# A change to a kernel

A Trainium2 kernel in raw Bass. Each change is traced through the code before it is run; then its result is given, and at the end why.

## The inputs

From the reference program:

~~~python
D_MODEL = 1024
BATCH = 1
SEQ = 512
DEPTH = 2
N_A_LAYERS = DEPTH // 2
N_B_LAYERS = DEPTH - N_A_LAYERS
HEAD_DIM = 64
MIX_WIDTH = D_MODEL
MEM_HEADS = 4
MEM_WIDTH = MEM_HEADS * HEAD_DIM
MAIN_WIDTH = MIX_WIDTH - MEM_WIDTH
CHUNK = 128
A_GROUPS = 6
A_GROUP_DIM = MAIN_WIDTH // A_GROUPS
FOX_HEADS = MAIN_WIDTH // HEAD_DIM
Q_BLOCK = 128
N_MEM = 256
D_FF = -(-8 * D_MODEL // (3 * 256)) * 256
RMS_EPS = 1e-6
LN_EPS = 1e-5
FORGET_BIAS = 4.0
DEPTH_2 = 1
GRID_W = 64
CTX_LEN = 256
RWKV_WIDTH = 512
RWKV_HEAD = 64
RWKV_HEADS = RWKV_WIDTH // RWKV_HEAD
DECAY_LORA = 32
AAA_LORA = 32
GATE_LORA = 96
DIFF_WIDTH = D_MODEL - RWKV_WIDTH
DIFF_HEAD = 64
DIFF_HEADS = DIFF_WIDTH // (2 * DIFF_HEAD)
D_FF_2 = 2816
CONV_W = 3
ROPE_THETA = 10000.0
NORM_EPS = 1e-6
LN_X_EPS = 64e-5
SUBLN_EPS = 1e-5
ATTN_SCALE = DIFF_HEAD ** -0.5
RWKV_COLS = 3 * RWKV_WIDTH + DECAY_LORA + AAA_LORA + GATE_LORA
DIFF_QK = DIFF_HEADS * 2 * DIFF_HEAD
DIFF_V = DIFF_HEADS * 2 * DIFF_HEAD
def setup_inputs(seed=0):
    out = dict(first_inputs(seed))
    for name, value in second_inputs(seed + 1).items():
        if name != "x":
            out[name + "_2"] = value
    return out
def setup_inputs(seed=0):
    import zlib
    import numpy as np
    out = dict(_drawn_inputs(seed))
    spreads = {}
    factors = {'ln_mem': 5.145,
     'ln_v_b': 5.96,
     'b_forget': 28.248,
     'b_mod_2': 3.492,
     'g_pre_mix_2': 6.924,
     'g_post_mix_2': 8.0,
     'g_pre_ffn_2': 5.818,
     'g_post_ffn_2': 8.0,
     'w2_fwd_2': 43.373,
     'a0_fwd_2': 8.0,
     'a2_fwd_2': 5.32,
     'w2_bwd_2': 41.506,
     'a0_bwd_2': 8.0,
     'a2_bwd_2': 5.351,
     'k_a_2': 2.724,
     'r_k_2': 3.559,
     'ln_x_w_2': 200.0,
     'ln_x_b_2': 200.0,
     'lam_q1_2': 8.0,
     'lam_k1_2': 8.0,
     'lam_q2_2': 39.027,
     'lam_k2_2': 8.0,
     'subln_w_2': 200.0,
     'ffn_conv_b_2': 8.0,
     'ln_shared': 5.384,
     'c_ctx_2': 2.803,
     'w0_fwd_2': 6.923,
     'w0_bwd_2': 6.378,
     'k_k_2': 44.321}
    for name, (base, spread) in spreads.items():
        noise = np.random.default_rng([zlib.crc32(name.encode()), seed]).standard_normal(out[name].shape)
        drawn = base * np.exp(spread * noise) if base else spread * noise
        out[name] = jnp.asarray(drawn.astype(out[name].dtype))
    for name, factor in factors.items():
        out[name] = (out[name] * factor).astype(out[name].dtype)
    return out
~~~

## The kernel

This version passes the check below. Parts that the changes do not touch are left out, as marked.

~~~python
from contextlib import ExitStack
import numpy as np
import concourse.bass as bass
from concourse import mybir
F32 = mybir.dt.float32
ALU = mybir.AluOpType
ACT = mybir.ActivationFunctionType
AX_X = mybir.AxisListType.X
P = 128
D = 1024
KD = D // P
S = 512
# ... lines 13 to 17 left out
HEAD = 64
# ... lines 19 to 30 left out
O_MOD = O_CST + 512
O_SML = O_MOD + 256
# ... lines 33 to 50 left out
        self.eng, self.sem, self.count, self.per, self.i, self.k = eng, sem, 0, 0, None, 0
# ... lines 52 to 60 left out
        self.i, self.per, self.k = i, per, 0
# ... lines 62 to 65 left out
class Stream:
    def __init__(self, k, eng):
        self.k, self.eng, self.n, self.i, self.per = k, eng, 0, None, 0
    def enter(self, i, per):
        assert per % SLOTS == 0
        self.i, self.per, self.start = i, per, self.n
# ... lines 72 to 82 left out
    def take(self, kc, cols):
        n = self.n
        need = 16 * (n // SLOTS + 1)
        if self.i is not None:
            need = self.i * (16 * (self.per // SLOTS)) + need
        self.eng.wait_ge(self.k.tile_landed[n % SLOTS], need)
        self.n += 1
        return self.k.slot(n % SLOTS, kc, cols)
# ... lines 91 to 108 left out
    M = k.M
# ... lines 110 to 112 left out
def other_turns(k):
    M = k.M
    out = []
    for off, dst in ((A_MTOK, O_MEM), (A_CTOK, O_CTX)):
        tokens = view(M, off, 2, D)
        for f in range(0, KD, 2):
            out.append(([tokens[:, t, g * P:(g + 1) * P] for g in (f, f + 1) for t in range(2)],
                        M[:, dst + f * NM:dst + (f + 2) * NM]))
    return out
def load_rows(k, eng, which):
    rows = view(k.M, A_ROWS, 4, P)
    eng.wait_ge(k.rows_clear, 1)
    for n, (t, r, cnt, c0, width, src) in enumerate(k.row_sources.values()):
        if n % 2 == which:
            eng.dma_start(rows[r:r + cnt, t, c0:c0 + width], src).then_inc(k.rows_in, 16)
def turn_tensor(k, pe, bank, blocks):
    for j, b in enumerate(blocks):
        mm = pe.transpose(bank[:, j * P:(j + 1) * P], b, k.ident)
    mm.then_inc(k.turned, 1)
def input_phase(k, norm):
    def sync(k, sp):
        M, a = k.M, k.a
# ... lines 135 to 139 left out
    def tensor(k, pe):
        pe.wait_ge(k.const_in, 16)
        for n, (blocks, _) in enumerate(input_turns(k)):
# ... lines 143 to 151 left out
    def vector(k, dve):
        dve.memset(k.eps, RMS_EPS)
        dve.memset(view(k.M, A_ROWS, 512), 0.0).then_inc(k.rows_clear, 1)
        for n, (_, dst) in enumerate(input_turns(k)):
# ... lines 156 to 166 left out
    return Phase("input_norm", sync=sync, tensor=tensor, vector=vector, scalar=scalar)
# ... lines 168 to 177 left out
        self.before, k.outs = k.outs, k.outs + KD * len(outs)
# ... lines 179 to 222 left out
    return mm
def spread_columns(k, pe, out, root):
    for t in range(4):
        mm = pe.matmul(out[:, t * P:(t + 1) * P], k.ident[:, 32 * t:32 * t + 1].broadcast_to([P, P]), root, start=True, stop=True)
# ... lines 227 to 232 stand in the diff
                ("scale", 6), ("scale", 7), ("add", 7))
TMP_BANK, POST_BANK, PRE_BANK, SUM_BANK = 0, 1, 6, 7
class PostNorm:
    def __init__(self, k, src, gain, scratch):
# ... lines 237 to 240 left out
        self.sums, self.rstd = k.bank[SUM_BANK][:, 0:P], k.bank[POST_BANK]
# ... lines 242 to 263 left out
def root_scalar(k, act, j):
    act.wait_ge(j.summed, j.nth + 1)
    act.activation(j.root, j.sums, ACT.Sqrt, bias=k.eps).then_inc(j.rooted, 1)
# ... lines 267 to 296 left out
def update_pool(k, pool, j):
    for n, c in enumerate(POOL_CHUNKS):
# ... lines 299 to 307 left out
    def __init__(self, k, src, outs, scratch, post=None):
        self.src, self.outs, self.post = src, outs, post
        self.sq, self.root = view(k.M, scratch, SQUARES, S), view(k.M, scratch + SQUARES * S, P)
        self.sums, self.rstd = k.bank[SUM_BANK][:, P:2 * P], k.bank[PRE_BANK]
        self.before, k.outs = k.outs, k.outs + KD * len(outs)
# ... lines 313 to 344 left out
class Phase:
    soft = False
    first_scalar = None
    def __init__(self, name, sync=None, tensor=None, vector=None, scalar=None, pool=None):
        self.name, self.sync, self.tensor, self.vector, self.scalar, self.pool = name, sync, tensor, vector, scalar, pool
    def steps(self, engine):
        step = {"sync": self.sync, "tensor": self.tensor, "vector": self.vector, "scalar": self.scalar, "pool": self.pool}[engine]
        return step if isinstance(step, list) else [step] if step else []
    def done(self, engine):
        return [step for step in self.steps(engine) if step]
def block_feature(pe, bank, w, c0, m, rhs, kc, k0=0, start=True, stop=True):
# ... lines 356 to 358 left out
def settle(k, pe, phase):
    for other, s in k.phase_end.items():
        if other != "tensor":
            pe.wait_ge(s, k.phase_index[phase] + 1)
class Lead:
    def __init__(self, phase, norm):
        self.phase, self.norm = phase.name, norm
        phase.soft = True
    def block(self, k, pe, bank, w, rhs, settled=True):
# ... lines 368 to 371 left out
        if settled:
            settle(k, pe, self.phase)
# ... lines 374 to 377 left out
def build(nc, a, out, stop=None, consts=None):
    k = Kit()
    k.a = a
    with ExitStack() as ctx:
        k.M = ctx.enter_context(nc.sbuf_tensor("sbuf", [P, WORDS], F32))
        k.psum = ctx.enter_context(nc.psum_tensor("psum", [P, 8 * 512], F32))
        k.bank = [k.psum[:, 512 * i:512 * (i + 1)] for i in range(8)]
# ... lines 385 to 389 left out
        M = k.M
# ... lines 391 to 400 left out
        k.turned, k.turn_read, k.out_sent, k.half_done = sem("turned"), sem("turn_read"), sem("out_sent"), sem("half_done")
        k.dve_steps, k.act_steps = sem("dve_steps"), sem("act_steps")
        k.norms, k.sums, k.posts, k.outs = 0, 0, 0, 0
# ... lines 404 to 409 left out
        k.eps = M[:, O_SML + 204:O_SML + 205]
# ... lines 411 to 445 left out
        def _(sp):
# ... lines 447 to 451 left out
        def _(pe):
# ... lines 453 to 458 left out
        def _(dve):
# ... lines 460 to 465 left out
        def _(act):
# ... lines 467 to 472 left out
        def _(pool):
# ... lines 474 to 501 left out
def norm_phase(k, name, pre, post, fills=None):
# ... lines 503 to 536 left out
    return Phase(name, sync=fills.sync if fills else None, tensor=tensor, scalar=scalar, vector=vector, pool=pool)
# ... lines 538 to 544 left out
    j.sth, k.sums = k.sums, k.sums + 1
    return j
def mem_projection(k, L):
# ... lines 548 to 567 left out
    return Phase(f"mem_projection{L}", sync=sync, tensor=[keys, values, None], vector=vector)
def beside(phase, other, at_step):
    steps = phase.done("tensor")
    steps[at_step:at_step] = other.done("tensor")
    def each(name, parts):
        return (lambda k, eng: [step(k, eng) for step in parts]) if parts else None
    return Phase(phase.name, sync=each("sync", other.done("sync") + phase.done("sync")), tensor=steps,
                 vector=each("vector", phase.done("vector") + other.done("vector")),
                 scalar=each("scalar", phase.done("scalar") + other.done("scalar")), pool=phase.pool)
# ... lines 577 to 579 left out
def input_projection_a(k, aside, lead):
    t0 = k.plan
    k.plan += 7
    M = k.M
# ... lines 584 to 586 left out
    read = k.sem("in_a_read")
# ... lines 588 to 596 left out
    def sync(k, sp):
# ... lines 598 to 602 left out
        for n, name in enumerate(("ln_v_g", "ln_v_b")):
# ... lines 604 to 611 left out
    def tensor(k, pe):
        for h in range(4):
            if h % 2 == 0:
                wt = k.pe_stream.take(KD, 256)
# ... lines 616 to 625 left out
        for u in range(len(units)):
            for p in SEVEN_ORDER:
                n = SEVEN_ORDER.index(p)
                if u == 0 and n < 4:
                    pe.wait_ge(read, n + 1)
# ... lines 631 to 633 left out
            k.pe_stream.n += 1
# ... lines 635 to 659 left out
    def scalar(k, act):
# ... lines 661 to 663 left out
        for h in range(4):
# ... lines 665 to 669 left out
            act.activation(U[:, h, :], k.bank[h], ACT.Gelu_apprx_tanh).then_inc(read, 1)
# ... lines 671 to 677 left out
    return Phase("input_projection_a", sync=sync, tensor=tensor, scalar=scalar, vector=vector)
def spatial_prepare(k):
    M = k.M
    V, WS, BC = view(M, A_V, 4, MAIN), view(M, A_WS, 12, P), view(M, A_BC, 3, MAIN)
    turned, st = k.sem("ws_turned"), k.sem("v_stats")
    stats, mv = view(M, O_SML, 4, 12), view(M, O_SML + 48, 4, 2)
# ... lines 684 to 712 left out
        act.activation(mv[:, :, 1:2], mv[:, :, 1:2], ACT.Sqrt).then_inc(rooted, 1)
    return Phase("spatial_prepare", tensor=tensor, vector=vector, scalar=scalar)
def spatial_gate(k):
    M = k.M
    V, WS, BC, U, MIX = (view(M, A_V, 4, MAIN), view(M, A_WS, 12, P), view(M, A_BC, 3, MAIN), view(M, A_B, 6, S),
                         view(M, A_MIX, KD, S))
    mixed, read = k.sem("spatial_mixed"), k.sem("spatial_read")
    def tensor(k, pe):
        for g in range(6):
            if g >= 4:
                pe.wait_ge(read, g - 3)
            for c in range(4):
                mm = pe.matmul(k.bank[g % 4][:, c * P:(c + 1) * P], V[:, c, g * P:(g + 1) * P], WS[:, 6 + g, :],
                               start=True, stop=True)
            mm.then_inc(mixed, 1)
    def vector(k, dve):
        for g in range(6):
            dve.wait_ge(mixed, g + 1)
            bias = BC[:, 2:3, g * P:(g + 1) * P].broadcast_to([P, 4, P])
            ins = dve.tensor_tensor(MIX[:, g, :].rearrange("p (c t) -> p c t", c=4),
                                    k.bank[g % 4][:, :].rearrange("p (c t) -> p c t", c=4), bias, ALU.add)
            ins.then_inc(read, 1)
            dve.wait_ge(read, g + 1)
            dve.tensor_tensor(MIX[:, g, :], MIX[:, g, :], U[:, g, :], ALU.mult)
    return Phase("spatial_gate", tensor=tensor, vector=vector)
ATTENTION_SIGNALS = ("scored", "maxed", "raised", "ready", "turned", "copied", "halved", "valued", "inverted", "spread",
                     "spread_read", "taken")
def attention_output(k, L, w, post):
    M = k.M
    if k.attention is None:
        k.attention = {x: k.sem(f"attention_{x}") for x in ATTENTION_SIGNALS}
        k.attention_count = {x: 0 for x in ATTENTION_SIGNALS}
    scored, maxed, raised, _, turned, copied, halved, valued, inverted, spread, spread_read, taken = (
        k.attention[x] for x in ATTENTION_SIGNALS)
    fox = 6 if L else 0
    factor = 1.0 if L else HEAD ** -0.5
    pairs = fox + 2
    units = [(c, i) for c in range(pairs) for i in range(4)]
    N, NF = 4 * pairs, 4 * fox
    u0, c0, f0 = k.attention_count["copied"], k.attention_count["valued"], k.attention_count["halved"]
    for x, n in (("scored", 2 * N), ("maxed", 2 * N), ("raised", 2 * N), ("turned", 2 * N), ("copied", N), ("halved", NF),
# ... lines 754 to 761 left out
    read, r0 = k.out_read, KD * (post.nth // 2)
# ... lines 763 to 767 left out
    top, total, scale = view(M, O_SML, 4), view(M, O_SML + 4, 4, 4), view(M, O_SML + 20, 4, 4)
    half = lambda h: slice(64 * h, 64 * h + 64)
    keys = lambda n: P * (units[n][1] + 1) if n < NF else NM
    bank_of = lambda b: k.bank[b if b < 6 else b - 6]
    def score(n, h):
        return (k.bank[2 * ((n + 1) % 2) + h] if n < NF else k.bank[4 + h])[:, :keys(n)]
    def raised_rows(n, h):
        return PR[:, 2 * (n % 2) + h, :keys(n)]
    def turned_keys(n, h):
        return k.bank[4 + h][:, :keys(n)] if n < NF else k.bank[6][:, NM * h:NM * h + NM]
    def weights(c, h, j):
        return PT[:, c % 2, 4 * h + j, :] if c < fox else PTM[:, c - fox, 2 * h + j, :]
    def value(c, h, j):
        head = 2 * (c if c < fox else c - fox) + h
        return (V if c < fox else VM)[:, j, head * HEAD:(head + 1) * HEAD]
    product_bank = lambda c: k.bank[6 if c < fox else 7]
    spread_bank = lambda c: k.bank[7 if c < fox else 6]
    out = lambda c: MIX[:, c if c < fox else 6 + c - fox, :]
    def sync(k, sp):
        load_columns(k, w, 0, D)
    def scores(pe, n):
        c, i = units[n]
        if n < NF:
            if n >= 2:
                pe.wait_ge(raised, by_head(n - 2, 1))
        elif n > NF:
            pe.wait_ge(raised, by_head(n - 1, 1))
        elif fox:
            pe.wait_ge(copied, by_unit(n - 1))
            pe.wait_ge(halved, f0 + n)
        for h in range(2):
            rows = half(h)
            q, key = (Q[rows, c, i * P:(i + 1) * P], K[rows, c, :keys(n)]) if n < NF else \
                (QM[rows, c - fox, i * P:(i + 1) * P], KM[rows, c - fox, :])
            mm = pe.matmul(score(n, h), q, key, start=True, stop=n >= NF)
            if n >= NF:
                mm.then_inc(scored, 1)
        if n >= NF:
            return
        if n == 0:
            pe.wait_ge(k.bf_in, 32)
        for h in range(2):
            rows = slice(64 * h, 64 * h + 12)
            head = 64 * h + 2 * c + h
            pe.matmul(score(n, h), k.ident[rows, head:head + 1].broadcast_to([12, P]), NEGC[rows, :keys(n)], start=False, stop=False)
        for h in range(2):
            pe.matmul(score(n, h)[:, i * P:], k.ident, k.causal, start=False, stop=True).then_inc(scored, 1)
    def turns(pe, n):
        c, i = units[n]
        if n >= NF:
            if n % 4 == 0 and c > fox:
                pe.wait_ge(spread_read, by_pair(c - 1))
            elif n > NF:
                pe.wait_ge(copied, by_unit(n - 1))
            elif fox:
                pe.wait_ge(taken, by_pair(c - 1))
        for h in range(2):
            pe.wait_ge(raised, by_head(n, h))
            if 1 <= n < NF:
# ... lines 827 to 830 left out
    def values(pe, c):
        pe.wait_ge(copied, by_unit(4 * c + 3))
        if c < fox:
            pe.wait_ge(halved, f0 + 4 * c + 4)
        if c == fox and fox:
# ... lines 836 to 838 left out
        n = 4 if c < fox else 2
        for j in range(n):
            q0 = j * P if c < fox else 0
# ... lines 842 to 845 left out
        if 1 <= c < fox:
# ... lines 847 to 852 left out
    def tensor(k, pe):
        tiles = {}
        def block(b, q):
            if q == 0 and b % 2 == 0:
                tiles[b // 2] = k.pe_stream.take(KD, 256)
            if q == 0 and b >= 6:
                pe.wait_ge(read, r0 + b - 5)
            if b == 0 and (q >= 6 or fox):
                pe.wait_ge(taken, by_pair(q - 6 + fox if q >= 6 else q))
            mm = pe.matmul(bank_of(b), tiles[b // 2][:, q, (b % 2) * P:(b % 2) * P + P], MIX[:, q, :], start=q == 0, stop=q == KD - 1)
            if q == KD - 1:
                mm.then_inc(k.half_done, 1)
        early = iter([(b, q) for q in range(6) for b in range(4)])
        def fill(n):
# ... lines 867 to 874 stand in the diff
            if n < NF:
                if n % 4 == 0 and c >= 1:
                    values(pe, c - 1)
                if n + 1 == NF:
                    fill(2)
                    values(pe, c)
                    scores(pe, NF)
                    fill(1)
            elif n % 4 == 3 and c < pairs - 1:
                fill(1)
                values(pe, c)
                fill(2)
            elif n < N - 1:
                fill(3)
        fill(24)
# ... lines 890 to 900 left out
    def vector(k, dve):
# ... lines 902 to 920 left out
        def take(c):
            dve.wait_ge(spread_read, by_pair(c))
            dve.wait_ge(valued, by_pair(c))
            dve.tensor_tensor(out(c), product_bank(c), SP[:, c % 2, :], ALU.mult).then_inc(taken, 1)
        for n in range(N):
            c, i = units[n]
            maximum(n)
            if 1 <= n < NF:
                copy(n - 1)
            if i == 0 and c >= 1 and n != NF:
                invert(c - 1)
            if n + 1 == NF:
                copy(n)
                invert(c)
            if i == 2 and c >= 1 and not (fox and c == fox):
                take(c - 1)
            elif fox and n == NF:
                take(c - 1)
        invert(pairs - 1)
        take(pairs - 1)
        for b in range(KD):
            dve.wait_ge(k.half_done, 2 * t0 + b + 1)
            dve.tensor_copy(Y[:, b, :], bank_of(b)).then_inc(read, 1)
            if b >= 1:
                post_add_vector(k, dve, post, b - 1)
    def scalar(k, act):
        def power(n):
            c, i = units[n]
            for h in range(2):
# ... lines 950 to 953 left out
                act.activation(raised_rows(n, h), score(n, h), ACT.Exp, bias=top[:, u:u + 1], scale=factor,
                               accum_out=total[:, 2 * (c % 2) + h, i:i + 1]).then_inc(raised, 1)
        def copy(n):
            c, i = units[n]
            act.wait_ge(turned, by_head(n, 0 if n < NF else 1))
            if c < fox:
# ... lines 960 to 962 left out
            else:
                if fox:
                    act.wait_ge(valued, by_pair(fox - 2))
                dst, src = PTM[:, c - fox, :, i * P:(i + 1) * P], k.bank[6]
            act.activation(dst, src.rearrange("p (j q) -> p j q", q=P), ACT.Copy).then_inc(copied, 1)
        def read_spread(c):
            act.wait_ge(spread, by_pair(c))
# ... lines 970 to 975 stand in the diff
            if n >= 1 and n != NF:
                copy(n - 1)
            if n < NF and i == 1 and c >= 1:
                read_spread(c - 1)
            elif n + 1 == NF:
                copy(n)
                read_spread(c)
            elif n > NF and i == 0:
                read_spread(c - 1)
        copy(N - 1)
        read_spread(pairs - 1)
        load_root_table(k, act)
        for b in range(KD):
            act.wait_ge(read, r0 + b + 1)
            post_square_scalar(k, act, post, b, Y[:, b, :])
    return Phase(f"attention_output{L}", sync=sync, tensor=tensor, vector=vector, scalar=scalar)
# ... lines 992 to 999 left out
        self.S, self.CP = view(k.M, scratch, 2, 2, 512), view(k.M, copies, 3, N2)
# ... lines 1001 to 1091 left out
    def __init__(self, tile, x, turned, inputs, out, by_token=False):
        self.tile, self.inputs, self.out, self.by_token = tile, inputs, out, by_token
        self.x = (x[:, 0:4, 0:N2], x[:, 0:4, N2:S], x[:, 4:8, 0:N2], x[:, 4:8, N2:S])
        self.turned = [turned[:, n, :, :] for n in range(4)]
def input_projection_b(k, lead):
    t0 = k.plan
    k.plan += 11
    M = k.M
# ... lines 1100 to 1104 left out
    read, logged = k.sem("in_b_read"), k.sem("forget_logged")
# ... lines 1106 to 1124 left out
    def tensor(k, pe):
        for h in range(4):
            if h % 2 == 0:
                wt = k.pe_stream.take(KD, 256)
# ... lines 1129 to 1134 left out
        for u in range(len(units)):
            for p in SEVEN_ORDER:
                if u == 0 and SEVEN_ORDER.index(p) < 4:
                    pe.wait_ge(read, SEVEN_ORDER.index(p) + 1)
# ... lines 1139 to 1143 left out
    def scalar(k, act):
        for h in range(4):
            act.wait_ge(k.half_done, 2 * t0 + h + 1)
            act.activation(K[:, h, :], k.bank[h], ACT.Copy).then_inc(read, 1)
        for u in range(len(units)):
            seven.copy(act, u)
            if u == FORGET + 1:
                act.wait_ge(k.half_done, 2 * (t0 + 7))
                act.activation(Z, k.bank[7][0:12, :], ACT.Copy).then_inc(read, 1)
# ... lines 1153 to 1157 left out
    def vector(k, dve):
        seven.input_sums(dve, 0)
        seven.weight_sums(dve, 0)
        for u in range(len(units)):
# ... lines 1162 to 1170 left out
            if u == FORGET + 1:
                dve.wait_ge(k.bf_in, 16)
                dve.wait_ge(read, 5)
# ... lines 1174 to 1213 left out
def ffn_up(k, name, nth, w1, w2, c1, c2, lead, conv=None, aside=None):
    t0 = k.plan
    k.plan += 2 * UNITS
    M, s, gate = k.M, k.up, 1 if conv else 0
# ... lines 1218 to 1293 left out
    def scalar(k, act):
        for u in range(UNITS):
# ... lines 1296 to 1298 left out
            for n, (b, c) in enumerate(((1, "c21"), (0, "c12"))):
                act.wait_ge(s["added"], added(u, c, gate))
                act.activation(TG[:, b, :], TG[:, b, :], ACT.Silu).then_inc(s["gated"], 1)
    def conv_scalar(k, act):
        for u in range(UNITS):
# ... lines 1304 to 1311 left out
            for n, b in enumerate((1, 0)):
                act.wait_ge(s["tapped"], conv_unit(u, 2 * n + gate + 1))
# ... lines 1314 to 1393 left out
        for _ in range(3):
# ... lines 1395 to 1416 left out
    ph = Phase(name, sync=sync, tensor=tensor, vector=vector, scalar=conv_scalar if conv else scalar)
    ph.soft = True
    return ph
def ffn_down(k, name, nth, w, post, up, aside=None):
    t0 = k.plan
    k.plan += 16
    M, s, G = k.M, k.down, KD // 2
# ... lines 1424 to 1447 left out
    def tensor(k, pe):
# ... lines 1449 to 1455 left out
        for t, (p, what) in enumerate(early):
# ... lines 1457 to 1461 left out
        settle(k, pe, up)
        if aside:
            norm_tensor(k, pe, aside, k.bank[7])
        for n, (g, p) in enumerate(order):
# ... lines 1466 to 1486 left out
        k.pe_stream.n += 4 * G
# ... lines 1488 to 1547 left out
    return Phase(name, sync=sync, tensor=tensor, vector=vector, scalar=scalar)
def first_block_phases(k, stop):
    M = k.M
    k.plan = 0
    k.ws_in, k.bf_in = k.sem("spatial_in"), k.sem("b_forget_in")
    k.bf = M[0:12, O_SML + 200:O_SML + 201]
    k.scrap = M[0:1, O_SML + 202:O_SML + 203]
    A, B, Y, MN = view(M, A_A, KD, S), view(M, A_B, KD, S), view(M, A_Y, KD, S), view(M, A_MN, KD, NM)
    g = lambda name, base: (lambda c: col(k, name, base + c))
    ad = Adaptive(k)
    ph = []
    for L in range(2):
        if L == 0:
            mix = PreNorm(k, k.H, [(g("ln_mix_pre", 0), A, None)], A_SCR)
            ph.append(input_phase(k, mix))
# ... lines 1563 to 1574 stand in the diff
        stage = attention_output(k, L, k.a["w_out"][L], post)
        pre = PreNorm(k, k.H, [(g("ln_ffn_pre", 8 * L), A, None)], A_HID, post)
        ph.append(joined(stage, norm_phase(k, f"ffn_norm{L}", pre, post, ad.fills(k))))
        lead = Lead(ph[-1], pre)
        if stop == f"hmix{L}":
            return ph
        if L == 0:
            aside = make_norm(k, "mem_norm1", k.memT, NM, [(g("ln_mem", 8), k.memT, None)], F_ASIDE)
        else:
            aside = make_norm(k, "ctx_norm", k.ctxT, NC_CTX, [(lambda c: derived_col(k, "gc", c), k.ctxT, lambda c: mod_col(k, c, 1))], F_ASIDE)
        ph.append(ffn_up(k, f"ffn_up{L}", L, k.a["w_ffn_gate"][L], k.a["w_ffn_up"][L], 0, 0, lead, aside=aside))
        post = PostNorm(k, Y, g("ln_ffn_post", 8 * L), A_SCR)
        stage = ffn_down(k, f"ffn_down{L}", L, k.a["w_ffn_down"][L], post, f"ffn_up{L}", aside)
        if L == 0:
            nxt = PreNorm(k, k.H, [(g("ln_shared", 0), B, None), (g("ln_mix_pre", 8), A, None)], A_MIX, post)
            ph.append(joined(stage, norm_phase(k, f"layer_norm{L}", nxt, post, mem_projection(k, 1))))
        else:
            nxt = PreNorm(k, k.H, [(lambda c: derived_col(k, "gx", c), A, lambda c: mod_col(k, c))], A_HID, post)
            ph.append(joined(stage, norm_phase(k, f"layer_norm{L}", nxt, post, ad.fills(k))))
            k.adaptive, k.second_lead = ad, Lead(ph[-1], nxt)
        if stop == f"h{L}":
            return ph
    return ph
T_ALL = NC_CTX + S
# ... lines 1599 to 1610 left out
D_LAM = D_P + 6 * T_ALL
# ... lines 1612 to 1617 left out
R_KK = R_V + 4 * T_ALL
# ... lines 1619 to 1621 left out
R_TMP = R_YB + 4 * S
# ... lines 1623 to 1649 left out
class Adaptive:
    def __init__(self, k):
        self.done = 0
        self.rows_out, self.turned = k.sem("mod_rows_out"), k.sem("mod_turned")
        self.rows = view(k.M, A_TMP + 3 * S, 256)
        self.silu = k.sem("cond_silu")
        self.SIL, self.MOD = view(k.M, O_MOD + 144, KD, 2), view(k.M, O_MOD, 48, 2)
        self.w = k.a["w_mod_2"][0].rearrange("(c p) n -> p c n", p=P)
    def fills(self, k, banks=(5, 2, 3, 4, 5)):
        g, t0, rows = self.done, k.plan, self.rows
# ... lines 1660 to 1677 stand in the diff
        def turn(k, pe):
            pe.wait_ge(self.rows_out, g + 1)
            for n in range(2):
                for i in range(4):
                    mm = pe.transpose(turned[i][:, n, :], rows[own[i], n * P:(n + 1) * P], k.ident[own[i], own[i]])
                    if n == 1:
                        mm.then_inc(self.turned, 1)
        def first_scalar(k, act):
            for n, name in enumerate(("c_2", "c_ctx_2")):
# ... lines 1687 to 1692 left out
        def vector(k, dve):
# ... lines 1694 to 1696 left out
            for i in range(4):
                two = slice(8 * g + 2 * i, 8 * g + 2 * i + 2)
                ins = dve.tensor_tensor(self.MOD[:, two, :], turned[i], bias[:, 2 * i:2 * i + 2, :].broadcast_to([P, 2, 2]), ALU.add)
            k.dve.link(ins)
            self.derive(k, dve, g)
        ph = Phase(f"mods{g}", sync=sync, tensor=[products, None, turn], vector=vector, scalar=scalar)
        ph.first_scalar = first_scalar if g == 0 else None
# ... lines 1704 to 1720 left out
def diff_projection(k, lead):
    t0 = k.plan
    k.plan += 6
    M = k.M
# ... lines 1725 to 1727 left out
    read = k.sem("diff_read")
# ... lines 1729 to 1731 left out
    L = view(M, D_LAM, 4, HEAD)
    prod = view(M, D_P, 2, HEAD)
    lam = view(M, O_SML + 100, 4)
    turned, dots, exps, roped = k.sem("rotated"), k.sem("lam_dots"), k.sem("lam_exps"), k.sem("roped")
# ... lines 1736 to 1740 left out
    def sync(k, sp):
# ... lines 1742 to 1746 left out
        for n, name in enumerate(("lam_q1_2", "lam_k1_2", "lam_q2_2", "lam_k2_2")):
# ... lines 1748 to 1750 left out
    def tensor(k, pe):
        for h, half in enumerate(halves):
            if h % 2 == 0:
                wt = k.pe_stream.take(KD, 256)
            if h >= 4:
                pe.wait_ge(read, last_user(h) + 1)
            two = [k.bank[2 * pair(h)], k.bank[2 * pair(h) + 1]]
            if h == 0:
                lead.block(k, pe, two[0], wt, lambda q: A[:, q, :])
                continue
            if half[0] == "v":
                for n in range(3):
                    dst = two[n // 2][:, (n % 2) * 256:(n % 2 + 1) * 256]
                    mm = block_token(pe, dst, tok(3 * half[2] + n), wt, KD)
            else:
                c0 = (half[1] % 2) * P
                if half[0] == "k":
                    block_feature(pe, two[1][:, :NC_CTX], wt, c0, P, lambda q: C[:, q, :], KD)
                mm = block_feature(pe, two[0], wt, c0, P, lambda q: A[:, q, :], KD)
# ... lines 1770 to 1772 left out
            for n in turned_at.get(h, ()):
                pe.wait_ge(read, 4 if n < 4 else n + 1)
# ... lines 1775 to 1777 left out
    def vector(k, dve):
        for h, half in enumerate(halves):
# ... lines 1780 to 1786 left out
            else:
                _, c, t = half
                ins = dve.tensor_copy(V[:, 3 * t:3 * t + 3, c * 256:(c + 1) * 256],
                                      k.psum[:, o:o + 768].rearrange("p (a b) -> p a b", a=3))
            ins.then_inc(read, 1)
            if h == 3:
                dve.wait_ge(k.rope_in, 16 * 6)
                for n in range(2):
                    k.dve.link(dve.tensor_tensor(prod[:, n, :], L[:, 2 * n, :], L[:, 2 * n + 1, :], ALU.mult))
# ... lines 1796 to 1804 left out
    def scalar(k, act):
        act.wait_ge(dots, 1)
        act.activation(lam[:, 0:2], lam[:, 0:2], ACT.Exp).then_inc(exps, 1)
    return Phase("diff_projection", sync=sync, tensor=tensor, vector=vector, scalar=scalar)
def diff_attention(k):
    M = k.M
    Q, K, V = view(M, D_Q, 4, S), view(M, D_K, 4, T_ALL), view(M, D_V, TT, 512)
    MIX, SQ = view(M, A_MIX, KD, S), view(M, D_SQ, 4, S)
    PT, PR = view(M, D_PT, 2, TT, S), view(M, D_P, 3, 2, T_ALL)
    top, total, ratio, floor = view(M, O_SML, 2, 2), view(M, O_SML + 4, 4, 2, 4), view(M, O_SML + 36, 2), view(M, O_SML + 40, 4, 4)
    units = [(h, i) for h in range(4) for i in range(4)]
    N = len(units)
    scored, maxed, raised, ready, turned, copied, valued, taken = (
        k.attention[x] for x in ("scored", "maxed", "raised", "ready", "turned", "copied", "valued", "taken"))
# ... lines 1819 to 1823 left out
    def scores(pe, u, m):
        h, i = units[u]
        if u >= 1:
            pe.wait_ge(raised, m0 + 2 * u - 1 + m)
        r = slice(64 * m, 64 * m + 64)
        pe.matmul(k.bank[2 * m], Q[r, h, i * P:(i + 1) * P], K[r, h, 0:512], start=True, stop=True)
        pe.matmul(k.bank[2 * m + 1][:, :256], Q[r, h, i * P:(i + 1) * P], K[r, h, 512:768], start=True,
                  stop=True).then_inc(scored, 1)
# ... lines 1832 to 1891 left out
    def take(dve, h):
        dve.wait_ge(valued, h0 + h + 1)
        dve.tensor_copy(MIX[:, 4 + h, :], k.bank[VALUE]).then_inc(taken, 1)
# ... lines 1895 to 1920 left out
    ph = Phase("diff_attention", tensor=tensor, vector=vector, scalar=scalar)
    ph.soft = True
    return ph
def diff_sum(k, pe, h):
    SQ, floor = view(k.M, D_SQ, 4, S), view(k.M, O_SML + 40, 4, 4)
    squared, summed, _, _ = k.diffpost
# ... lines 1927 to 1941 left out
    bank, rhs, chunks = {"context": (k.bank[1][:, :NC_CTX], C, range(KD)), "first": (k.bank[0], A, range(0, KD // 2)),
                         "last": (k.bank[0], A, range(KD // 2, KD))}[what]
# ... lines 1944 to 1948 left out
def diff_spread(k, pe):
    inverted, spread, n0 = k.diffpost[3], k.attention["spread"], k.attention_count["spread"]
    ROOT = view(k.M, D_ROOT, 4, P)
# ... lines 1952 to 1954 left out
def diff_post(k, mods):
    M = k.M
    O, ROOT = view(M, A_MIX, KD, S)[:, 4:8, :], view(M, D_ROOT, 4, P)
    _, summed, rooted, inverted = k.diffpost
    spread, n0 = k.attention["spread"], k.attention_count["spread"]
    g = M[:, O_SML + 110:O_SML + 111]
    products, _, turn = mods.tensor
# ... lines 1962 to 1980 left out
    ph = Phase("diff_post", sync=mods.sync, tensor=tensor, vector=vector, scalar=scalar)
    ph.soft = True
# ... lines 1983 to 2001 left out
        sp.dma_start(tile("sums", rows, h * CH, CH), const("incl", rows, 0, CH)).then_inc(k.rwkv_in, 16)
        sp.dma_start(tile("sums", rows, other.start, CH), const("strict", rows, other.start, CH)).then_inc(k.rwkv_in, 16)
# ... lines 2004 to 2006 left out
    sp.dma_start(tile("sums", everything, P, P), const("strict", everything, 0, P)).then_inc(k.rwkv_in, 16)
    sp.dma_start(tile("headsum", everything, 0, P), const("headsum", everything, 0, P)).then_inc(k.rwkv_in, 16)
N_RWKV_LOADS = 2 * 8 + 4 + 9
def rwkv_projection(k):
    t0 = k.plan
    k.plan += 6
    M = k.M
# ... lines 2014 to 2019 left out
    SQ, N = view(M, R_TMP, 2, T_ALL), view(M, R_TMP + 2 * T_ALL, 2, T_ALL)
# ... lines 2021 to 2031 left out
    of = lambda n, x: n - first[x] if first[x] <= n < first[x] + 4 else None
# ... lines 2033 to 2061 left out
    def begin(k, name, eng):
        steps = k.rwkv_steps[name] = k.rwkv_steps[name](k, eng)
        next(steps)
        return steps
    def tensor(k, pe):
        steps = begin(k, "tensor", pe)
        for n, (x, f) in enumerate(items):
# ... lines 2069 to 2076 left out
            two = [k.bank[2 * pair(n)], k.bank[2 * pair(n) + 1]]
            _, _, m, c0 = part(n)
# ... lines 2079 to 2088 left out
            block_feature(pe, two[0][0:m, :], wt, c0, m, lambda q: A[:, q, :], KD).then_inc(k.half_done, 1)
# ... lines 2090 to 2116 left out
    def scalar(k, act):
        steps = begin(k, "scalar", act)
        for n, (x, f) in enumerate(items):
# ... lines 2120 to 2140 left out
            else:
                dst, taps, m, _ = part(n)
# ... lines 2143 to 2155 left out
            if x == "r":
# ... lines 2157 to 2159 left out
                act.activation(N[:, f % 2, :], k.psum[:, 512 * 6:512 * 6 + T_ALL], ACT.Sqrt).then_inc(rooted, 1)
# ... lines 2161 to 2165 left out
    def vector(k, dve):
        steps = begin(k, "vector", dve)
# ... lines 2168 to 2177 left out
        for n, (x, f) in enumerate(items):
# ... lines 2179 to 2186 left out
            else:
                dst, taps, m, _ = part(n)
# ... lines 2189 to 2209 left out
    ph = Phase("rwkv_projection", sync=sync, tensor=tensor, vector=vector, scalar=scalar)
    ph.soft = True
# ... lines 2212 to 2224 left out
def rwkv_loop(k):
    M = k.M
# ... lines 2227 to 2247 left out
    both = lambda name, w: mask(k, name, 0, 2 * w).rearrange("p (d w) -> p d w", d=2).unsqueeze(2).broadcast_to([P, 2, 4, w])
# ... lines 2249 to 2272 left out
    def tensor_steps(k, pe):
        wait = lambda name, value: pe.wait_ge(sems[name], value)
# ... lines 2275 to 2289 left out
        def prepare(n, d):
# ... lines 2291 to 2331 left out
                mm.then_inc(sems["turned"], 1)
# ... lines 2333 to 2403 left out
        nothing = iter(())
# ... lines 2405 to 2451 left out
    def scalar_steps(k, act):
        wait = lambda name, value: act.wait_ge(sems[name], value)
# ... lines 2454 to 2457 left out
        def exps(b, d):
# ... lines 2459 to 2467 left out
            act.activation(GAM[b % 2][d].unsqueeze(3), incl[:, :, :, CH - 1:CH], ACT.Exp, scale=DECAY).then_inc(sems["exps"], 1)
        def tokens_copied(value, dst, bank, scale=1.0):
# ... lines 2470 to 2509 left out
    def vector_steps(k, dve):
        wait = lambda name, value: dve.wait_ge(sems[name], value)
# ... lines 2512 to 2516 left out
        def rate_products(b):
# ... lines 2518 to 2520 left out
            for d in range(2):
                rate, Kf, _ = of_block(b, d)
                wait("rated", prep(b, d))
                dve.scalar_tensor_tensor(out=Kf, in0=rate, scalar=-1.0, in1=ka, op0=ALU.add, op1=ALU.mult).then_inc(sems["k_gain"], 1)
            for d in range(2):
                rate, _, _ = of_block(b, d)
                wait("k_gain", prep(b, d))
                dve.tensor_tensor(rate, rate, src["KK"][:, :, block_tokens(b, d)], ALU.mult).then_inc(sems["kka"], 1)
        def key_products(b):
            for d in range(2):
                _, Kf, _ = of_block(b, d)
# ... lines 2532 to 2534 left out
        def products(b, d):
            rate, Kf, Bf = of_block(b, d)
            at_tokens = lambda name: src[name][:, :, block_tokens(b, d)].rearrange("p f (c t) -> p f c t", c=2)
            tile = AR[b % 2][d]
            wait("exps", prep(b, d))
            dve.tensor_tensor(tile[:, :, :, 0, :], tile[:, :, :, 0, :], at_tokens("KK"), ALU.mult)
            if main(2 * b):
                dve.tensor_tensor(tile[:, :, :, 1, :], tile[:, :, :, 1, :], at_tokens("R"), ALU.mult)
            wait("k_made", prep(b, d))
            k.dve.link(dve.tensor_tensor(Kf, Kf, Bf, ALU.mult))
            wait("kka", prep(b, d))
            dve.tensor_tensor(Bf, rate, Bf, ALU.mult).then_inc(sems["prods"], 1)
# ... lines 2547 to 2617 left out
        wait = lambda name, value: pool.wait_ge(sems[name], value)
# ... lines 2619 to 2639 left out
    def remaining(name):
        def steps(k, eng):
# ... lines 2642 to 2645 left out
def mixer_output(k, w, post):
    M = k.M
# ... lines 2648 to 2651 left out
    AB, G, SQ = view(M, A_A, 4, S), view(M, A_A + 4 * S, 4, S), view(M, R_KK, 2, S)
    ROOT, CENTRE, eps = view(M, R_KK + 2 * S, 4, P), view(M, R_KK + 3 * S, P), M[:, O_SML + 206:O_SML + 207]
# ... lines 2654 to 2656 left out
    read, r0 = k.out_read, KD * (post.nth // 2)
# ... lines 2658 to 2672 left out
    def tensor(k, pe):
        two_heads = mask(k, "headsum", 48, 32)
        tiles = []
        def gate(f):
# ... lines 2677 to 2730 left out
        for b in range(KD):
            if b >= 4:
                pe.wait_ge(read, r0 + b - 3)
            part(b, late if b < 4 else order(b)).then_inc(k.half_done, 1)
        post_sum_tensor(k, pe, post)
    def scalar(k, act):
# ... lines 2737 to 2745 left out
        def root(f):
            act.wait_ge(summed, n0 + f + 1)
            act.activation(ROOT[:, f, :], sum_bank(f)[:, f * P:(f + 1) * P], ACT.Sqrt, bias=eps, scale=1.0 / HEAD).then_inc(rooted, 1)
# ... lines 2749 to 2756 left out
        for b in range(KD):
            act.wait_ge(read, r0 + b + 1)
            post_square_scalar(k, act, post, b, OUT[:, b, :])
    def vector(k, dve):
# ... lines 2761 to 2781 left out
        for b in range(KD):
            dve.wait_ge(k.half_done, 2 * t0 + b + 1)
            dve.tensor_copy(OUT[:, b, :], block_bank(b)).then_inc(read, 1)
# ... lines 2785 to 2787 left out
def second_block_phases(k, stop, out):
    M = k.M
    k.rope_in, k.rwkv_in = k.sem("rope_in"), k.sem("rwkv_in")
    A, Y = view(M, A_A, KD, S), view(M, A_Y, KD, S)
    ph = []
    ph += [diff_projection(k, k.second_lead), diff_attention(k)]
    k.adaptive.rows = k.memT.rearrange("p a b -> p (a b)")[:, 0:256]
    mods = k.adaptive.fills(k, (5, 3, 4, 5, 6))
# ... lines 2796 to 2799 left out
    post = PostNorm(k, Y, lambda c: derived_col(k, "pm", c), A_SCR)
    stage = mixer_output(k, k.a["w_out_2"][0], post)
# ... lines 2802 to 2810 left out
    post = PostNorm(k, Y, lambda c: derived_col(k, "pf", c), A_SCR)
    stage = ffn_down(k, "ffn_down2", 2, k.a["w_down_2"][0], post, "ffn_up2")
# ... lines 2813 to 2816 left out
    turned, copied, last_copied = k.turned, k.turn_read, k.sem("final_last_copied")
    n0 = 2 * KD + 1
    o = out[0].rearrange("(t p) d -> p t d", p=P)
    bank = lambda c: k.bank[2 + c % 5]
# ... lines 2821 to 2880 left out
    earlier = [b[None, :] < a[:, None], b[None, :] > a[:, None]]
# ... lines 2882 to 2912 left out
~~~

## The check

Each version is built for the chip and then run in the instruction-level simulator with its race detector on. The run must end, and the outputs must be finite and agree with the reference within bounds. A version can fail by a data race, a semaphore race, a deadlock, NaN or inf, wrong values, a read of memory that it has not written, or a refusal by the build. The simulator fills memory that was never written with NaN and refuses most reads of bytes that still belong to an earlier tile.

## Change 1, to the kernel above

~~~diff
--- before.py
+++ after.py
@@ -227,6 +227,8 @@
     return mm
 def load_root_table(k, act):
     act.activation(k.M[0:1, O_SML + 205:O_SML + 206], k.eps[0:1, :], ACT.Sqrt)
+def load_power_table(k, act):
+    act.activation(k.M[0:1, O_SML + 205:O_SML + 206], k.eps[0:1, :], ACT.Exp)
 POOL_CHUNKS = (0, 2, 3, 5, 6)
 VECTOR_CHUNKS = (1, 4, 7)
 UPDATE_ORDER = (("scale", 0), ("scale", 1), ("scale", 2), ("add", 1), ("scale", 3), ("scale", 4), ("scale", 5), ("add", 4),
@@ -867,8 +869,12 @@
             for b, q in [x for _, x in zip(range(n), early)]:
                 block(b, q)
         scores(pe, 0)
+        if not fox:
+            scores(pe, 1)
+            settle(k, pe, "spatial_gate")
+            fill(3)
         for n in range(N):
-            if n + 1 < N and n + 1 != NF:
+            if n + 1 < N and n + 1 != NF and (fox or n):
                 scores(pe, n + 1)
             turns(pe, n)
             c = units[n][0]
@@ -970,6 +976,7 @@
             if c >= 2:
                 act.wait_ge(taken, by_pair(c - 2))
             act.activation(SP[:, c % 2, :], spread_bank(c), ACT.Copy).then_inc(spread_read, 1)
+        load_power_table(k, act)
         for n in range(N):
             c, i = units[n]
             power(n)
@@ -1563,12 +1570,15 @@
             memory = make_norm(k, "mem_norm0", k.memT, NM, [(g("ln_mem", 0), MN, None)], A_TMP)
             ph.append(input_projection_a(k, memory, Lead(ph[-1], mix)))
             prepare = beside(spatial_prepare(k), mem_projection(k, L), 1)
-            mods, gate = ad.fills(k, (4, 5, 6, 7, 4)), spatial_gate(k)
+            mods, gate = ad.fills(k, (7, 7, 7, 7, 7)), spatial_gate(k)
             products, _, turn = mods.tensor
             prepare.scalar = [prepare.scalar, mods.first_scalar]
+            prepare.soft = True
             ph.append(prepare)
-            ph.append(Phase(gate.name, sync=mods.sync, tensor=[products, gate.tensor, turn], scalar=mods.scalar,
-                            vector=[gate.vector, mods.vector]))
+            steps = [lambda k, pe: products(k, pe, range(3)), lambda k, pe: settle(k, pe, prepare.name), gate.tensor,
+                     lambda k, pe: products(k, pe, range(3, 4)), turn]
+            ph.append(Phase(gate.name, sync=mods.sync, tensor=steps, scalar=mods.scalar, vector=[gate.vector, mods.vector]))
+            ph[-1].soft = True
         else:
             ph.append(input_projection_b(k, Lead(ph[-1], nxt)))
         post = PostNorm(k, Y, g("ln_mix_post", 8 * L), A_SCR)
@@ -1660,18 +1670,18 @@
         self.done += 1
         k.plan += 4
         out = k.bank[banks[0]][:, 0:256]
-        turned = [k.bank[b][:, 256:260].rearrange("p (n two) -> p n two", two=2) for b in banks[1:]]
+        turned = [k.bank[b][:, 256 + 8 * i:260 + 8 * i].rearrange("p (n two) -> p n two", two=2) for i, b in enumerate(banks[1:])]
         own = [slice(32 * i, 32 * i + 2) for i in range(4)]
         def sync(k, sp):
             for t in range(4):
                 c = 1024 * g + 256 * t
                 k.sp_stream.load(self.w[:, :, c:c + 256], KD, 256)
-        def products(k, pe):
+        def products(k, pe, tiles=range(4)):
             if g == 0:
                 pe.wait_ge(self.silu, 1)
-            w = [k.pe_stream.take(KD, 256) for _ in range(4)]
+            w = {i: k.pe_stream.take(KD, 256) for i in tiles}
             for q in range(KD):
-                for i in range(4):
+                for i in tiles:
                     mm = pe.matmul(out[own[i], :], self.SIL[:, q, :], w[i][:, q, :], start=q == 0, stop=q == KD - 1)
                     if q == KD - 1:
                         mm.then_inc(k.half_done, 2)
~~~

### Trace

1. The hunks, in order.
   - A new `load_power_table`: one ScalarE Exp from `k.eps[0:1]` into word `O_SML + 205`.
   - Attention tensor, layer 0 only: `scores(pe, 1)`, `settle(k, pe, "spatial_gate")` and `fill(3)` now come before the loop. The loop guard gains `(fox or n)`.
   - Attention scalar: a call of `load_power_table` before the unit loop, in both layers.
   - Phases: layer 0 mods banks change from (4,5,6,7,4) to all 7. `prepare` and the gate phase become soft. The products are split 3 + 1 around `gate.tensor`.
   - `fills`: transpose outputs sit at columns 256+8i..260+8i, and `products` takes a `tiles` argument held in a dict.

2. The table load. It reads `k.eps` (word 204), written by `dve.memset(k.eps, RMS_EPS)` in the input phase. It writes word 205, the word `load_root_table` already uses as a dump. `k.scrap` is 202 and the mixer's eps is 206, so no printed tensor overlaps 205. In attention the writers are both on ScalarE, whose `turned` waits between them follow from its own `raised` increments, and no printed line reads 205. Exp(1e-6) is finite. `Exp` with no bias tensor is legal, as in `diff_projection`. This closes.

3. What does `soft` remove? `Lead.__init__` sets `phase.soft = True` on the previous phase, and `lead.block` then calls `settle(k, pe, self.phase)`. `ffn_up` is soft, and `ffn_down` calls `settle(k, pe, up)`. So a soft phase lets the next phase's TensorE code begin before the other engines end it, and a later `settle` restores the wait. The builder lines are left out, but both uses agree. Soft `prepare` frees the gate phase's tensor code, and the soft gate frees attention's.

4. Gate phase, first step: `products(k, pe, range(3))` before `settle(... prepare.name)`. It waits `self.silu >= 1`, takes three tiles through their landed semaphores, and writes partitions 0..1, 32..33 and 64..65 of bank 7, columns 0..255. Could an engine still be reading bank 7 for `prepare`? `mem_projection(k, 1)` also runs joined with `norm_phase`, whose banks are 0, 1, 6 and 7, which suggests the projection uses 2 to 5. The bank of the WS transposes stands in lines 684 to 712, left out. No conflict is shown.

5. Second step: `settle` waits for VectorE's, ScalarE's and GpSimd's end of `spatial_prepare`. Then `gate.tensor` writes banks 0..3 and reads V and WS. At g=4 it waits `read >= 1`, at g=5 `read >= 2`, as before. Gate inputs are therefore complete.

6. Third step: `products(..., range(3, 4))` takes the fourth tile and writes partitions 96..97 of bank 7, with start at q=0. Does this start erase the other three results? By the Trainium skill's PSUM page, `first_mm` clears bits, not data, over the quadrants written only. Quadrant 3 belongs to this group alone. The first three groups start in their own quadrants, as before. This closes.

7. Counts. Each tile adds 2 to `half_done` at q=7, so the four add 8 and match `k.plan += 4`. The takes stay in order 0,1,2,3, the order in which `sync` loads them. Formerly all four finished together; now the first three finish earlier, and the fourth comes after `gate.tensor`. `w[i]` with a dict finds w[3] in the second call. Callers that pass no tiles get `range(4)`. The lambdas bind `products` and `prepare` late, but both names are assigned only when L == 0.

8. Turn. `pe.wait_ge(self.rows_out, g + 1)` comes after ScalarE's copy of bank 7 columns 0..255 into rows, so the transposes do not meet that read. Outputs: i=0 256..259, i=1 264..267, i=2 272..275, i=3 280..283, all disjoint. A later transpose's start clears bits only, and nothing accumulates. VectorE reads the same `turned` list that TensorE writes; the four increments at n=1 remain. The wait line itself is left out.

9. Is one bank legal for the four transposes? Inputs are `rows[own[i]]`, starting at partitions 0, 32, 64 and 96, hence four row groups. Outputs cover all 128 partitions of bank 7. The Trainium skill's PSUM page says different row tiles must not write the same bank at the same time. The old list gave banks 5, 6, 7 and 4, one for each row tile. No wait stands between the transposes now. This is a real hazard on silicon. In the check, these are TensorE writes in one queue to disjoint bytes, and whether its detector models row tiles against each other is not shown. The suspicion stays open as a possible bank conflict.

10. Attention in layer 0: fox=0, NF=0, pairs=2, N=8. `scores(pe, 0)` takes no wait branch and writes banks 4 and 5, columns 0..255. It may run before the gate phase's vector and scalar code ends. Those use banks 0..3 (`gate.vector`) and bank 7 (mods). The old mods banks 4 and 5 would have clashed; the new ones do not. KM was made in `prepare`, settled in step 5, and QM comes from the earlier projection.

11. `scores(pe, 1)` has n > NF and waits `raised` by_head(0, 1). Could this hang? ScalarE must finish mods, which needs products already issued. VectorE must finish the gate and mods, which needs `turn`, already issued. Then VectorE's maximum and ScalarE's power of unit 0 need only `scores(0)`. The scalar loop does power(0), then power(1), then copy(0), so unit 0's power does not need a turn. No cycle forms. Overwriting banks 4 and 5 is covered by `raised` of head 1, whose ScalarE activations follow one another, and power follows the maximum.

12. `settle(k, pe, "spatial_gate")` names `gate.name`. Then `fill(3)` yields (0,0), (1,0), (2,0): banks 0, 1 and 2, tiles taken at b=0 and b=2, MIX[:,0,:] read. The gate's final MIX multiply and bank reads lie before that settle. Block b=0 at q=0 waits for nothing else, as q<6 and fox is 0. The tile order 0, 1 is the `load_columns` order, after the four mods tiles.

13. Loop. At n=0 scores(1) is skipped, being already issued. `turns(0)` writes bank 6, which no gate code uses. n=1 issues scores(2) after `raised` of unit 1. n=6 issues scores(7), and n=7 issues nothing. Each unit is scored once. `values(c)` writes bank 7 (`product_bank`), after the settle covering the mods reads. `zip(range(n), early)` loses no item, since the range ends first, and `fill(24)` drains the rest. In layer 1 fox=6, so the guard is unchanged.

14. Weighing. Waits, counts, tile order and bank ownership close where printed. The riskiest new accesses are the early scores in banks 4 and 5, closed by moving the mods to bank 7, and the three early products, whose former reader is not printed. The open danger is the four row tiles into bank 7, which would show as B if the check models it. All other printed evidence is for a pass, so a narrow pass is forecast.

Verdict before the run: it passes the check (chance of passing: 62 in 100).

### Result

The version failed with a data race.

~~~text
PsumBankConflict: PSUM bank conflict (core 0): PE WRITE(psum) and the earlier PE WRITE(psum) both use PSUM bank 7, partitions 0-31, and nothing orders them: the earlier instruction is PE instruction #456 and engine PE is only synchronized with PE instructions through #455. PSUM collision: two Tensor Engine matmuls from different row tiles (stationary operands at SBUF partitions 0 and 32, tiling mode 32x128) write the same PSUM bank quadrant (partitions 0-127 and 0-127) without ordering. The PE array runs different row tiles of one tiling mode concurrently; on trn2 this is NRT error 1004 (PSUM_COLLISION) at 4 or more fp32 columns per matmul and silently wrong sums at 1-2 columns.
Prior Instruction I-1098 :  PE Matmult wait:S[mod_rows_out]>=1 out=[dt.float32@psum_set+3840:[[4096, 128], [1, 2]]] in=[dt.float32@sbuf_set+16896:[[53100, 2], [1, 2]], dt.float32@sbuf_set+50176:[[53100, 2], [1, 128]]] start_tensor_calc=True stop_tensor_calc=True is_transpose=True tile_size=(32, 128) tile_position=(0, 0) 
Current Instruction I-1099 :  PE Matmult out=[dt.float32@psum_set+3848:[[4096, 128], [1, 2]]] in=[dt.float32@sbuf_set+1716128:[[53100, 2], [1, 2]], dt.float32@sbuf_set+1749376:[[53100, 2], [1, 128]]] start_tensor_calc=True stop_tensor_calc=True is_transpose=True tile_size=(32, 128) tile_position=(32, 0) 
~~~

## Trying a fix

Step 9 found it: `(7, 7, 7, 7, 7)` gives PE #456 (row tile 0) and its unordered successor (row tile 32) bank 7, at +3840 and +3848. Repair: banks 6, 2, 3 and 7, with banks 2 and 3 written only after `gate.vector` reads them: `read >= 4`.

~~~diff
--- before.py
+++ after.py
@@ -728,4 +728,5 @@
                                start=True, stop=True)
             mm.then_inc(mixed, 1)
+        pe.wait_ge(read, 4)
     def vector(k, dve):
         for g in range(6):
@@ -1571,5 +1572,5 @@
             ph.append(input_projection_a(k, memory, Lead(ph[-1], mix)))
             prepare = beside(spatial_prepare(k), mem_projection(k, L), 1)
-            mods, gate = ad.fills(k, (7, 7, 7, 7, 7)), spatial_gate(k)
+            mods, gate = ad.fills(k, (7, 6, 2, 3, 7)), spatial_gate(k)
             products, _, turn = mods.tensor
             prepare.scalar = [prepare.scalar, mods.first_scalar]
~~~

Each row tile now owns a bank, and banks 4 and 5 stay free for the early scores. The wait covers the gate reads of banks 2 and 3 and needs only groups already issued, so no cycle forms. Attention's writes to banks 2, 6 and 7 follow its `settle`. No count or space changes. A second fault in the early scores or fills, hidden by the first stop, is the main risk. Chance of passing: 82 in 100.

The patched version passed the check.

The pass confirms that four distinct banks end the conflict; it was not run on a chip. The fault is cured: the transposes no longer share a bank. The patch gives up having every transpose in bank 7. `pe.wait_ge(read, 4)` also holds back the fourth tile's product, which writes bank 7 and needs no gate read; just before `turn` would do. No run tested that wait alone. That attention's writes to the new banks, bank 3 among them, come after VectorE's reads rests in part on the code that raises the `phase_end` semaphores, which is left out.

## Why change 1 failed

The deciding rule, in the message and on the PSUM page that step 9 cites, is that different row tiles of one tiling mode must not write one bank and quadrant at once, and software must order them. Separate banks protected the transposes before the change.

A chip is at risk too: both sources give silently wrong sums at 1-2 fp32 columns, and each transpose writes 2. The exact transpose pair was not run on a chip.

The trace in hindsight. Step 9 left the matter open because "whether its detector models row tiles against each other is not shown", and step 14 turned that doubt into a pass at 62.

The check's list does not name a PSUM bank conflict, but it does name a data race, and the skill page says that software must order this kind of pair, so the rule was strong reason to forecast a failure. The default `banks=(5, 2, 3, 4, 5)`, like the old list that step 9 read, gives the transposes four distinct banks.

Step 9's appeal to "one queue to disjoint bytes" gave no protection. Nor did step 8's "all disjoint": bytes do not decide this hazard. Step 14 also ranked the early scores and products as the riskiest accesses, above the hazard that it called the open danger. The patched version keeps both of those and passes.

The recounts of `half_done` in step 7, of `fill(3)` in step 12 and of the scores in step 13 hold.

To carry over. When a change moves small TensorE transposes or matmuls into a common PSUM bank, compare the start partitions of their stationary operands: writes from different row tiles of one tiling mode into one bank and quadrant need a wait or an explicit drain between them, or else separate banks, even at disjoint columns on one queue. Column tiles sharing a bank in disjoint partitions are a different, allowed case.
